# A change to a kernel

A Trainium2 kernel in raw Bass. Each change is traced through the code before it is run; then its result is given, and at the end why.

## The inputs

From the reference program:

~~~python
D_MODEL = 1024
BATCH = 1
SEQ = 512
DEPTH = 1
NSA_HEADS = 8
NSA_KV_HEADS = 2
NSA_HEAD_DIM = 64
NSA_GROUP = NSA_HEADS // NSA_KV_HEADS
NSA_WIDTH = NSA_HEADS * NSA_HEAD_DIM
CMP_BLOCK = 32
CMP_STRIDE = 16
SLC_BLOCK = 64
SLC_TOPK = 16
WINDOW = 512
Q_BLOCK = 128
FORCE_SCORE = 1e4
NEG_INF = -1e30
RWKV_HEADS = 8
RWKV_HEAD_DIM = 64
RWKV_WIDTH = RWKV_HEADS * RWKV_HEAD_DIM
DECAY_RANK = 64
ICLR_RANK = 64
VRES_RANK = 32
GATE_RANK = 128
LNX_EPS = 1e-5 * RWKV_HEAD_DIM
D_FF = 2816
CONV_WIDTH = 3
EPS = 1e-6
NSA_Q_COLS = NSA_WIDTH
NSA_KV_COLS = NSA_KV_HEADS * NSA_HEAD_DIM
NSA_GATE_COLS = NSA_HEADS * 3
RWKV_SPLITS = (RWKV_WIDTH, RWKV_WIDTH, RWKV_WIDTH, DECAY_RANK, ICLR_RANK, GATE_RANK)
RWKV_COLS = sum(RWKV_SPLITS)
MERGE_COLS = 2 * D_MODEL
IN_SPLITS = (NSA_Q_COLS, NSA_KV_COLS, NSA_KV_COLS, NSA_KV_COLS, NSA_KV_COLS, NSA_KV_COLS, NSA_KV_COLS, NSA_GATE_COLS, RWKV_COLS, MERGE_COLS)
IN_COLS = sum(IN_SPLITS)
N_ATT_GROUPS = 3
ATT_HEADS_PER_GROUP = 4
def setup_inputs(seed=0):
    out = dict(first_inputs(seed))
    for name, value in second_inputs(seed + 1).items():
        if name != "x":
            out[name + "_2"] = value
    return out
def setup_inputs(seed=0):
    import zlib
    import numpy as np
    out = dict(_drawn_inputs(seed))
    spreads = {}
    factors = {'qk_gain': 3.752,
     'rwkv_k_k': 14.975,
     'rwkv_ln_b': 3.709,
     'conv_b_2': 8.0,
     'mlstm_i_bias_2': 64.0,
     'ffn2_pre_g_2': 2.734,
     'ffn2_post_g_2': 3.935}
    for name, (base, spread) in spreads.items():
        noise = np.random.default_rng([zlib.crc32(name.encode()), seed]).standard_normal(out[name].shape)
        drawn = base * np.exp(spread * noise) if base else spread * noise
        out[name] = __import__('jax').numpy.asarray(drawn.astype(out[name].dtype))
    for name, factor in factors.items():
        out[name] = (out[name] * factor).astype(out[name].dtype)
    return out
~~~

## The kernel

This version passes the check below. Parts that the changes do not touch are left out, as marked.

~~~python
from contextlib import ExitStack
import numpy as np
import concourse.bass as bass
from concourse import mybir
F32 = mybir.dt.float32
F32R = mybir.dt.float32r
ACT = mybir.ActivationFunctionType
ALU = mybir.AluOpType
AX = mybir.AxisListType
T = 512
D = 1024
KD = D // 128
FF = 2816
KF = FF // 128
# ... lines 15 to 19 left out
A_UNITS = 11
R_TILES = 14
M_TILES = 16
# ... lines 23 to 46 left out
class Index:
    def __init__(self, at, turn=None, per=0):
        assert per % 2 == 0
        self.at, self.turn, self.per = at, turn, per
        self.slot = at % 2
    def value(self, more=0):
        n = self.at + more
        return n if self.turn is None else self.turn * self.per + n
    def half(self):
        n = self.at // 2
        return n if self.turn is None else self.turn * (self.per // 2) + n
    def __add__(self, n):
        return Index(self.at + n, self.turn, self.per)
def build_program(nc, io):
# ... lines 61 to 64 left out
    def sem(name):
        if name not in sems:
            sems[name] = ctx.enter_context(nc.semaphore(name))
        return sems[name]
    with ctx:
# ... lines 70 to 73 left out
        h_hi = sb("h_hi", [128, KD, T], F32R)
        h_lo = sb("h_lo", [128, KD, T], F32R)
# ... lines 76 to 81 left out
        rst = sb("rst", [128, T])
        stat4 = sb("stat4", [128, 2, TB])
        eps, lnx_eps = sel[:, 3:4], sel[:, 4:5]
        psum = ctx.enter_context(nc.psum_tensor("psum", [128, 8, 512], F32))
        z1 = ExitStack()
        zm = sb("zm", [128, R_TILES + M_TILES, T + 1], scope=z1)
# ... lines 88 to 212 left out
        p0 = psum[:, 0]
# ... lines 214 to 217 left out
        p5 = psum[:, 5]
# ... lines 219 to 223 left out
        def half(n):
            return slice(64 * n, 64 * n + 64)
# ... lines 226 to 276 left out
        def _(pool):
            def low_part(g):
                pool.wait_ge(sem("hi_ready"), g.value(1))
# ... lines 280 to 287 left out
            def residual(m, ks):
                for k in ks:
# ... lines 290 to 300 left out
        def _(pe):
            def mm(out, lhsT, rhs, start=True, stop=True):
                return pe.matmul(out, lhsT, rhs, start=start, stop=stop)
            def mm_hi(out, slot, k, hi, lo, start):
                a = w_hi[:, slot, tok(k)]
                mm(out, a, hi, start, False)
                mm(out, a, lo, False, False)
            def mm_lo(out, slot, k, hi, stop):
                return mm(out, w_lo[:, slot, tok(k)], hi, False, stop)
            def open_unit(g):
                pe.wait_ge(sem("hi_ready"), g.value(1))
            def open_low(g, n):
                pe.wait_ge(sem("lo_ready"), 2 * g.value() + n + 1)
            def open_bank(o):
                if o.at >= 2 or o.turn is not None:
                    pe.wait_ge(sem(f"freed{o.slot}"), o.half())
            def unit(g, o, hi, lo, ready=None, ks=range(8), start=0, stop=7):
                if ks[0] == 0:
                    open_unit(g)
                    if start == 0:
                        open_bank(o)
                for k in ks:
                    if ready:
                        pe.wait_ge(sem(ready[0]), ready[1] + k + 1)
                    mm_hi(psum[:, o.slot], g.slot, k, hi[:, k], lo[:, k], k == start)
                for k in ks:
                    if k % 4 == 0:
                        open_low(g, k // 4)
                    last = mm_lo(psum[:, o.slot], g.slot, k, hi[:, k], k == stop)
                if ks[-1] in (7, stop):
                    last.then_inc(sem("unit_used"), 1)
# ... lines 332 to 335 left out
            def first_unit(g, o, r, nset):
                open_unit(g)
                open_bank(o)
                for k in range(KD):
                    pe.wait_ge(sem("h_ready"), 8 * nset + k + 1)
                    mm_hi(psum[:, o.slot], g.slot, k, h_hi[:, k], h_lo[:, k], k == 0)
# ... lines 342 to 344 left out
                for k in range(KD):
                    if k % 4 == 0:
                        open_low(g, k // 4)
                    last = mm_lo(psum[:, o.slot], g.slot, k, h_hi[:, k], k == KD - 1)
                last.then_inc(sem("unit_used"), 1)
# ... lines 350 to 367 left out
            def nsa_unit(c):
                unit(Index(c), Index(c), h_hi, h_lo)
# ... lines 370 to 386 left out
            for g in range(NG):
                last = mm((p5, p4)[g][:, 0:64], hid_rep[half(1), g].rearrange("p q n -> p (q n)"), cmp_w2[half(1), 1])
# ... lines 389 to 398 left out
            pe.wait_ge(sem("freed0"), 6)
# ... lines 400 to 411 left out
            for n, bank in ((4, p5), (5, p6)):
# ... lines 413 to 428 left out
            unit(Index(14), Index(14), h_hi, h_lo, ks=range(0, 4))
# ... lines 430 to 468 left out
            def loop_part(t, piece):
                n, first, end = LOOP_PIECES[t % 4][piece]
                w, ks = loop_unit(t, n), range(first, end)
                if ks[0] == 0:
                    open_unit(w)
                    pe.wait_ge(sem(f"freed{(w + -1).slot}"), (w + -1).half() + 1)
                for k in ks:
                    mm_hi(p0, w.slot, k, h_hi[:, k], h_lo[:, k], k == 0)
                for k in ks:
                    if k % 4 == 0:
                        open_low(w, k // 4)
                    last = mm_lo(p0, w.slot, k, h_hi[:, k], k == 7)
                if ks[-1] == 7:
                    last.then_inc(sem("unit_used"), 1)
# ... lines 483 to 487 left out
            unit(Index(14), Index(14), h_hi, h_lo, ks=range(4, 8))
# ... lines 489 to 492 left out
            for t in range(16):
# ... lines 494 to 498 left out
                if t < 15:
                    nsa_scores(t + 1)
                loop_part(t, 1)
# ... lines 502 to 514 stand in the diff
            def merge_unit(c):
                w = Index(A_UNITS + c)
                unit(w, w, h_hi, h_lo)
            def lora_up(c):
                bank_w, bank_a, bank_g = ((p2, p3, p4), (p5, p6, p7))[c % 2]
                if c >= 2:
                    pe.wait_ge(sem("lora_taken"), c - 1)
                    pe.wait_ge(sem("lora_g_taken"), c - 1)
# ... lines 523 to 528 stand in the diff
            for i in range(4):
                pe.wait_ge(sem("head_squared"), i + 2)
# ... lines 531 to 544 stand in the diff
                    pe.wait_ge(sem("lora_g_taken"), 3)
                if i >= 2:
# ... lines 547 to 554 stand in the diff
                    pe.wait_ge(sem("wm_ready"), n)
                for q, src in enumerate((a_t[:, i], tmp[:, 2 * i], dw[:, i], zm[:, 8 + i])):
                    last = pe.transpose(p2[:, tok(q)], src[:, tok(c)], ident[:])
                last.then_inc(sem("tr_done"), 1)
            def chunk_scores(n):
                i = n // 4
                bt, kt, ar = a_t[:, i], dw[:, i], tmp[:, 2 * i:2 * i + 2]
                if n:
                    pe.wait_ge(sem("sc_ready"), n)
                for a, lhs in enumerate((bt, kt)):
                    for e in range(2):
                        for h in range(2):
                            out = (p3, p4)[h][half(e), 128 * a:128 * a + 128].rearrange("p (a n) -> p a n", a=2)
                            mm(out, lhs[half(h), chunk(n, e)], ar[half(h), :, chunk(n, e)])
                for e in range(2):
                    for h in range(2):
                        last = mm((p3, p4)[h][half(e), 256:320], ar[half(h), 0, chunk(n, e)], bt[half(h), chunk(n, e)])
                last.then_inc(sem("sc_mm"), 1)
            def chunk_values(n):
                pe.wait_ge(sem("sc_ready"), n + 1)
                pe.wait_ge(sem("tm_ready"), n + 1)
                k = n % 4
                for h in range(2):
                    for e in range(2):
                        last = mm(p2[half(e), half(h)], sc[k][half(e), h, 128:192], tm[k][half(e), 2, half(h)])
                last.then_inc(sem("akv_mm"), 1)
            def bank_of(p):
                return p7[:, 256 * p:256 * p + 256].rearrange("p (h a n) -> p h a n", h=2, a=2)
            def term_of(p, h, e):
                return p5[half(e), 128 * p + 64 * h:128 * p + 64 * h + 64]
# ... lines 585 to 617 left out
            def apply_near(n):
# ... lines 619 to 625 left out
                for p in range(2):
                    k = (n + p) % 4
                    for h in range(2):
                        for e in range(2):
                            last = mm((p5, p6)[p][half(e), 192 * h:192 * h + 192], inv[half(e), p, h], wm[k][half(e), h])
                last.then_inc(sem("power_mm"), 1)
            def apply_far(n):
                pe.wait_ge(sem("power_ready"), 3 * n + 4)
                pe.wait_ge(sem("inv_far"), n // 2 + 1)
                for p in range(2):
                    k = (n + p) % 4
                    for h in range(2):
                        for e in range(2):
                            last = mm((p5, p6)[p][half(e), 192 * h:192 * h + 128], inv[half(e), p, h],
                                      wm[k][half(e), h, 0:128])
                    last.then_inc(sem("solve_mm"), 1)
            def state_terms(n):
                if n:
                    pe.wait_ge(sem("y_done"), n // 2)
                for p in range(2):
                    k, o = (n + p) % 4, 256 * p
                    pe.wait_ge(sem("solved"), n + p + 1)
                    for kind in range(6):
                        for h in range(2):
                            for e in range(2):
                                r, f, bank = half(e), half(h), (p0, p1)[e]
# ... lines 652 to 658 left out
            def state_step(m):
                pe.wait_ge(sem("terms_ready"), m // 4 + 1)
                pe.wait_ge(sem("state_ready"), state_count(m))
                for h in range(2):
                    last = mm(p0[half(h), 0:64], pt[half(h), m // 2 % 2, m % 2], st[half(h), m % 8])
                last.then_inc(sem("state_mm"), 1)
            def outer_y(n):
                m = 2 * n + 3
                pe.wait_ge(sem("state_ready"), state_count(m))
                for p in range(2):
                    for e in range(2):
                        for h in range(2):
# ... lines 671 to 681 stand in the diff
                if n:
                    state_step(2 * n - 4)
                if more:
                    turn_chunk(n + 2)
# ... lines 686 to 688 left out
                if more:
                    chunk_scores(n + 2)
# ... lines 691 to 694 left out
                if more:
                    chunk_values(n + 2)
# ... lines 697 to 701 left out
                if more:
                    turn_chunk(n + 3)
                second(n, True)
                fourth(n, True)
                if more:
                    chunk_scores(n + 3)
                apply_far(n)
                state_terms(n)
                if more:
                    chunk_values(n + 3)
# ... lines 712 to 714 left out
            def pair_sums(i):
# ... lines 716 to 721 left out
                mm((p3, p5)[i % 2], blk64[:], zm[:, i, 0:T]).then_inc(sem("bonus_mm"), 1)
# ... lines 723 to 740 left out
            merge_unit(26)
# ... lines 742 to 745 left out
            merge_unit(27)
# ... lines 747 to 750 left out
            merge_unit(28)
            pair_spread(2)
            pair_spread(3)
            merge_unit(29)
            with pe.Fori(0, 4) as i:
                for c in range(2):
# ... lines 757 to 760 left out
                    for n in range(0, 8, 4):
                        bank = psum[:, g.slot] if n == 0 else psum[:, 2 + c]
                        for k in range(n, n + 4):
                            pe.wait_ge(sem("h_ready"), 8 + k + 1)
                            mm_hi(bank, g.slot, k, h_hi[:, k], h_lo[:, k], k == n)
                        open_low(g, n // 4)
                        for k in range(n, n + 4):
                            last = mm_lo(bank, g.slot, k, h_hi[:, k], k == n + 3)
                    last.then_inc(sem("unit_used"), 1)
            with pe.Fori(0, 4) as i:
                for c in range(2):
                    g = Index(FIRST["out1"] + c, i, 2)
                    unit(g, g, y_hi, y_lo, ("y_ready", 0))
            def ffn_mm(f, hset, up, down, o, stat=None):
                if stat is None:
                    first_unit(Index(FIRST[up]), Index(o), 6, hset)
                else:
                    unit(Index(FIRST[up]), Index(o), h_hi, h_lo, ("h_ready", 8 * hset))
                    stat_of_acc(stat)
                unit(Index(FIRST[up] + 1), Index(o + 1), h_hi, h_lo)
                with pe.Fori(0, KF - 1) as i:
                    for c in range(2):
                        unit(Index(FIRST[up] + 2 + c, i, 2), Index(o + 2 + c, i, 2), h_hi, h_lo)
                with pe.Fori(0, 4) as i:
                    for c in range(2):
                        for n in range(3):
                            unit(Index(FIRST[down] + 3 * c + n, i, 6), Index(o + 2 * KF + c, i, 2),
                                 hid_hi[:, 8 * n:], hid_lo[:, 8 * n:], ("hid_ready", KF * f + 8 * n),
                                 ks=range(8 if n < 2 else KF - 16),
# ... lines 790 to 794 left out
            unit(Index(FIRST["mix"] + 1), Index(162), h_hi, h_lo)
            for i in range(2):
                for q in range(2):
# ... lines 798 to 800 left out
                    def v_blocks(n):
                        slot = (162 + 11 * hh + 6 + n) % 2
                        pe.wait_ge(sem(f"freed{slot}"), (ou + 6 + n).half() + 1)
# ... lines 804 to 809 left out
                    def att_scores(r):
# ... lines 811 to 815 left out
                        for n in (1, 2):
                            last = mm(p5[:, tok(n - 1)], qk_st[:, n, tok(r)], qk_st[:, 3 + n, tok(r)])
# ... lines 818 to 838 left out
                    for c in range(1, 9):
                        unit(gu + c, ou + c, h_hi, h_lo)
# ... lines 841 to 845 left out
                    for r in range(4):
# ... lines 847 to 849 left out
                        unit(gu + c, ou + c, h_hi, h_lo, ks=range(k, k + 2))
                        att_turn(r)
                        unit(gu + c, ou + c, h_hi, h_lo, ks=range(k + 2, k + 4))
# ... lines 853 to 857 left out
                    unit(gu + 11, ou + 11, h_hi, h_lo)
                    att_back(3)
            pe.wait_ge(sem("row_a"), 4)
            for n, row in enumerate((c_row, em_row)):
                for b in range(TB):
                    last = mm(p5[:, 16 * n + 4 * b:16 * n + 4 * b + 4], row[0:4, tok(b)], ident[0:4, 0:4])
            last.then_inc(sem("row_turned"), 1)
            def mlstm_head(i, more):
                gu, ou = Index(238, i, 10), Index(206, i, 10)
                def val_blocks(n):
                    slot = n % 2
                    pe.wait_ge(sem(f"freed{slot}"), (ou + 4 + n).half() + 1)
# ... lines 870 to 897 left out
                for c in range(1, 10):
                    unit(gu + c, ou + c, h_hi, h_lo)
# ... lines 900 to 909 left out
                if more:
                    unit(gu + 10, ou + 10, h_hi, h_lo)
# ... lines 912 to 914 left out
            with pe.Fori(0, 2) as i:
                for j in range(2):
                    g = Index(FIRST["branch"] + 3 * j, i, 6)
                    open_unit(g)
                    for c in range(2):
                        pe.wait_ge(sem(f"freed_b{c}"), 2 * i + j + 4)
                        for k in range(4):
                            pe.wait_ge(sem("att_split"), k + 1)
                            mm_hi(psum[:, 2 + c], g.slot, 4 * c + k, ah_hi[:, k], ah_lo[:, k], k == 0)
                        open_low(g, c)
                        for k in range(4):
                            last = mm_lo(psum[:, 2 + c], g.slot, 4 * c + k, ah_hi[:, k], k == 3)
                    last.then_inc(sem("unit_used"), 1)
                    for c in range(2):
                        unit(g + 1 + c, Index(246 + 2 * j + c, i, 4), h_hi, h_lo, ("h_ready", 40))
            with pe.Fori(0, 4) as i:
                for c in range(2):
                    unit(Index(FIRST["out2"] + c, i, 2), Index(254 + c, i, 2), y2_hi, y2_lo, ("y_ready", 8))
# ... lines 933 to 936 left out
        def _(act):
            def high_part(g):
                act.wait_ge(sem(f"raw_in{g.slot}"), (g.half() + 1) * 16)
                if g.at >= 2 or g.turn is not None:
                    act.wait_ge(sem("unit_used"), g.value(-1))
                act.activation(w_hi[:, g.slot], raw[:, g.slot], ACT.Copy).then_inc(sem("hi_ready"), 1)
# ... lines 943 to 951 left out
            def round_x(gains, k):
                act.activation(h_hi[:, k], x[:, k], ACT.Copy, scale=col(gains, k)).then_inc(sem("rounded"), 1)
# ... lines 954 to 956 left out
            high_part(Index(0))
            for k in range(KD):
# ... lines 959 to 962 left out
                if k == 4:
                    high_part(Index(1))
# ... lines 965 to 972 left out
            high_part(Index(2))
            def square_u(n, m):
                act.wait_ge(sem(f"freed{m % 2}"), m // 2 + 1)
                return act.activation(sq_nsa[n], u[:, m], ACT.Square)
            for c in range(3, 10):
                high_part(Index(c))
# ... lines 979 to 990 left out
            high_part(Index(10))
# ... lines 992 to 994 left out
            high_part(Index(11))
# ... lines 996 to 999 left out
            high_part(Index(12))
# ... lines 1001 to 1003 left out
            high_part(Index(13))
# ... lines 1005 to 1008 left out
            high_part(Index(14))
# ... lines 1010 to 1013 left out
            high_part(Index(15))
# ... lines 1015 to 1035 left out
            def scale_part(n):
                w = Index(A_UNITS + n)
                act.wait_ge(sem(f"freed{w.slot}"), w.half() + 1)
# ... lines 1039 to 1042 left out
                act.activation(mix_part[n % 2], zm[:, n, 1:], ACT.Copy, scale=omm[:, n:n + 1])\
                    .then_inc(sem("pre_mixed"), 1)
            nsa_exp(0)
            high_part(Index(16))
            for t in range(16):
# ... lines 1048 to 1055 left out
                if t % 4 != 1:
                    high_part(loop_unit(t, unit_ended(t)) + 2)
# ... lines 1058 to 1061 left out
            act.activation(zm[0:64, 12, 0:T], zm[0:64, 12, 0:T], ACT.Tanh)
            act.activation(zm[:, 13, 0:T], zm[:, 13, 0:T], ACT.Sigmoid).then_inc(sem("rank_ready"), 1)
# ... lines 1064 to 1066 left out
            def lora_take(c):
                bank_w, bank_a = ((p2, p3), (p5, p6))[c % 2]
# ... lines 1069 to 1075 left out
            high_part(Index(A_UNITS + 18))
# ... lines 1077 to 1080 left out
            high_part(Index(A_UNITS + 19))
            lora_take(1)
            lora_take(2)
            decay(1)
            decay(2)
# ... lines 1086 to 1092 stand in the diff
                act.wait_ge(sem("tr_done"), n + 1)
                act.activation(tm[k][:, 0], p2[:, 0:128], ACT.Copy, scale=-1.0)
                act.activation(wm[k][:, :, 0:64], p2[:, 128:256].rearrange("p (h k) -> p h k", h=2), ACT.Copy)
# ... lines 1096 to 1107 left out
            def near_applied(n):
# ... lines 1109 to 1112 left out
                for p in range(2):
                    last = act.activation(wm_pair[n // 2 % 2][:, p, :, 0:128],
                                          (p5, p6)[p][:, 0:384].rearrange("p (h n) -> p h n", h=2)[:, :, 0:128], ACT.Copy)
# ... lines 1116 to 1121 stand in the diff
                if n < 14:
                    turned(n + 2)
                near_applied(n)
# ... lines 1125 to 1139 left out
            high_part(Index(A_UNITS + 28))
# ... lines 1141 to 1144 left out
            for c in (29, 30, 31):
                high_part(Index(A_UNITS + c))
            act.wait_ge(sem("rwkv_out"), 4)
            act.wait_ge(sem("unit_used"), 41)
            for k in range(KD):
                act.activation(h_hi[:, k], x[:, k], ACT.Copy).then_inc(sem("rounded"), 1)
            act.wait_ge(sem("freed0"), 21)
            act.wait_ge(sem("freed1"), 20)
            for n in range(4):
                v = zm[:, R_TILES + 4 * n:R_TILES + 4 * n + 4, 1:]
# ... lines 1155 to 1157 left out
            def round_y(yset, stage):
                with act.Fori(0, 4) as i:
                    for c in range(2):
# ... lines 1161 to 1163 left out
                        high_part(Index(FIRST[stage] + 2 + c, i, 2))
            def high_parts(first, count):
                with act.Fori(0, count // 2) as i:
                    for c in range(2):
                        high_part(Index(first + c, i, 2))
            def tile_hi(r, a, gains, o, i, c):
                ob = Index(o + c, i, 2)
                act.wait_ge(sem("acc_done"), 9 * a + 1 + 2 * i + c)
                wait_apart(f"freed{ob.slot}", ob.half() + 1, "x_back")
                xt = tile_of(x, 2 * i + c)
                act.activation(tile_of(h_hi, 2 * i + c), xt, ACT.Copy, scale=col(gains, 2 * i + c))\
                    .then_inc(sem("rounded"), 1)
                act.activation(sq[:, ob.slot], xt, ACT.Square).then_inc(sem("squared"), 1)
            def square_f(o, last, i, c):
                ob = Index(o + c, i, 2)
                act.wait_ge(sem("unit_used"), last.value(1))
                act.activation(sq[:, ob.slot], psum[:, ob.slot], ACT.Square).then_inc(sem("squared"), 1)
            def down_tiles(down, tile, tail=0):
                def body(i, left=24):
                    for c in range(2):
                        for n in range(3):
                            if 3 * c + n < left:
                                high_part(Index(FIRST[down] + 3 * c + n + 2, i, 6))
                        tile(Index(FIRST[down] + 3 * c + 2, i, 6), i, c)
                if tail:
                    with act.Fori(0, 3) as i:
                        body(i)
                    for c in range(2):
                        for n in range(3):
                            if 3 * c + n < 4:
                                high_part(Index(FIRST[down] + 18 + 3 * c + n + 2))
# ... lines 1195 to 1199 left out
            with act.Fori(0, 4) as i:
                for c in range(2):
                    high_part(Index(FIRST["out1"] + 2 + c, i, 2))
                    tile_hi(1, 0, "norm_ffn", 49, i, c)
            stat_root(1)
            def ffn_act(f, up, o):
                with act.Fori(0, KF) as i:
                    gb, ub = Index(o, i, 2), Index(o + 1, i, 2)
                    if f == 0:
                        for c in range(2):
# ... lines 1210 to 1213 left out
                            high_part(Index(FIRST[up] + 2 + c, i, 2))
                            if c == 0:
                                wait_apart(f"freed{ob.slot}", ob.half() + 1, "x_back")
                                act.activation(tmp[:, 2], tmp[:, 0], ACT.Silu).then_inc(sem("silu_done"), 1)
                    else:
                        act.wait_ge(sem(f"freed{gb.slot}"), gb.half() + 1)
                        act.activation(tmp[:, 2], tmp[:, 4], ACT.Silu).then_inc(sem("silu_done"), 1)
                        for c in range(2):
                            high_part(Index(FIRST[up] + 2 + c, i, 2))
# ... lines 1223 to 1243 left out
            high_part(Index(FIRST["mix"] + 2))
# ... lines 1245 to 1250 left out
            for i in range(2):
                for q in range(2):
# ... lines 1253 to 1262 left out
                    for c in range(9):
                        high_part(gu + c)
# ... lines 1265 to 1272 left out
                    for r in range(4):
# ... lines 1274 to 1278 left out
                        if r % 2:
                            high_part(gu + 9 + r // 2)
            act.wait_ge(sem("att_out"), 16)
            act.dma_start(sel4[:], io["sel4"]).then_inc(sem("sel4_in"), 16)
            with act.Fori(0, 4) as i:
                gu, ou = Index(238, i, 10), Index(206, i, 10)
                for c in range(8):
                    slot = c % 2
                    if c < 4:
                        high_part(gu + c + 2)
# ... lines 1289 to 1292 left out
                        act.wait_ge(sem(f"freed{slot}"), (ou + c).half() + 1)
                        act.activation(ml_qk[:, c], ml_qk[:, c], ACT.Silu).then_inc(sem("ml_q_ready"), 1)
                    if c >= 6:
                        act.wait_ge(sem(f"freed{slot}"), (ou + c).half() + 1)
                        act.activation(ml_o[:, c - 6], ml_o[:, c - 6], ACT.Sigmoid)
                    if c >= 4:
                        high_part(gu + c + 2)
# ... lines 1300 to 1324 left out
                high_part(gu + 10)
                high_part(gu + 11)
# ... lines 1327 to 1329 left out
            act.wait_ge(sem("unit_used"), FIRST["branch"])
            for k in range(KD):
                act.activation(h_hi[:, k], mo[:, k], ACT.Copy).then_inc(sem("rounded"), 1)
# ... lines 1333 to 1335 left out
            with act.Fori(0, 2) as i:
                for j in range(2):
                    g = Index(FIRST["branch"] + 3 * j + 2, i, 6)
                    high_part(g)
                    for c in range(2):
                        high_part(g + 1 + c)
# ... lines 1342 to 1344 left out
            with act.Fori(0, 4) as i:
                for c in range(2):
                    high_part(Index(FIRST["out2"] + 2 + c, i, 2))
# ... lines 1348 to 1355 left out
        def _(dve):
            def take(g, o, dst):
                dve.wait_ge(sem("unit_used"), g.value(1))
                dve.tensor_tensor(dst, psum[:, o.slot], rst[:], ALU.mult).then_inc(sem(f"freed{o.slot}"), 1)
            def norm_bank(g, o):
                dve.wait_ge(sem("unit_used"), g.value(1))
                dve.tensor_tensor(psum[:, o.slot], psum[:, o.slot], rst[:], ALU.mult)\
                    .then_inc(sem(f"normed{o.slot}"), 1)
            def low_h(hset, k, src):
                dve.wait_ge(sem("rounded"), 8 * hset + k + 1)
                dve.tensor_tensor(h_lo[:, k], src[:, k], h_hi[:, k].bitcast(F32), ALU.subtract)\
                    .then_inc(sem("h_ready"), 1)
            def rms_rstd(r):
                dve.wait_ge(sem("stat_root"), r + 1)
                dve.reciprocal(rst[:], p3).then_inc(sem("stat_rstd"), 1)
# ... lines 1371 to 1375 left out
            def low_x(nset, gains, k):
                dve.wait_ge(sem("rounded"), 8 * nset + k + 1)
                dve.scalar_tensor_tensor(h_lo[:, k], x[:, k], col(gains, k), h_hi[:, k].bitcast(F32),
                                         ALU.mult, ALU.subtract).then_inc(sem("h_ready"), 1)
            dve.memset(zm[:, 0:R_TILES, 0:1], 0.0).then_inc(sem("zero_col"), 1)
# ... lines 1381 to 1394 left out
            def take_zm(c):
                w = Index(A_UNITS + c)
                take(w, w, zm[:, c, 1:])
# ... lines 1398 to 1401 left out
            dve.wait_ge(sem("freed0"), 3)
            dve.wait_ge(sem("freed1"), 3)
# ... lines 1404 to 1427 left out
            for q in range(4):
                rows_q = slice(32 * q, 32 * q + 32)
                dve.tensor_copy(v_cmp[rows_q, q], (p5, p4)[q % 2][rows_q, 0:64])
# ... lines 1431 to 1446 left out
            dve.scalar_tensor_tensor(u[:, 6], u[:, 6], gain[:, 1:2], p5, ALU.mult, ALU.mult)
# ... lines 1448 to 1531 left out
            def mix_previous(n):
                dve.wait_ge(sem("pre_mixed"), n + 1)
                dve.scalar_tensor_tensor(zm[:, n, 0:T], zm[:, n, 0:T], col("mu", n), mix_part[n % 2],
# ... lines 1535 to 1541 left out
            def take_loop(t):
                w = loop_unit(t, unit_ended(t))
                dve.wait_ge(sem("unit_used"), w.value(1))
                dve.tensor_tensor(zm[:, w.at - A_UNITS, 1:], p0, rst[:], ALU.mult).then_inc(sem(f"freed{w.slot}"), 1)
            for t in range(16):
# ... lines 1547 to 1550 left out
                if 1 <= t <= R_TILES:
                    mix_previous(t - 1)
                if t < 15:
                    nsa_max(t + 1)
# ... lines 1555 to 1560 stand in the diff
            dve.wait_ge(sem("prep"), 2)
            dve.memset(keep[:, ::64], 0.0).then_inc(sem("prep"), 1)
            dve.wait_ge(sem("zero_col"), 1)
            dve.wait_ge(sem("freed0"), 14)
            dve.wait_ge(sem("freed1"), 13)
# ... lines 1566 to 1574 stand in the diff
                    .then_inc(sem("kk_made"), 1)
            def gate_take(c):
                dve.wait_ge(sem("lora_done"), c + 1)
                dve.tensor_copy(g_t[:, c], (p4, p7)[c % 2]).then_inc(sem("lora_g_taken"), 1)
            def decay_scan(i):
# ... lines 1580 to 1585 stand in the diff
            dve.wait_ge(sem("head_root"), 2)
            dve.tensor_scalar(rs[:, 0:32], rs[:, 0:32], 1e-12, None, ALU.max).then_inc(sem("prep"), 1)
            dve.wait_ge(sem("prep"), 4)
            dve.reciprocal(rs[:, 0:32], rs[:, 0:32]).then_inc(sem("head_rstd"), 1)
            dve.wait_ge(sem("omm_ready"), 1)
            KEYS_AT, PAIR_AT = (4, 7, 12, 17), (10, 15, 20, 22)
            def keys_of(i):
# ... lines 1593 to 1598 left out
                dve.tensor_tensor(tmp[:, 2 * i + 1], zm[:, i, 0:T], x[:, 4 + i], ALU.mult).then_inc(sem("prep"), 1)
                dve.tensor_copy(l_end[:, i], x[:, 4 + i, 63::64])
                dve.wait_ge(sem("prep"), KEYS_AT[i] + 1)
                dve.tensor_tensor(kh, kh, zm[:, 4 + i, 0:T], ALU.mult).then_inc(sem("prep"), 1)
                dve.wait_ge(sem("prep"), KEYS_AT[i] + 3)
                dve.scalar_tensor_tensor(zm[:, i, 0:T], zm[:, i, 0:T], col("r_k", i), kh, ALU.mult, ALU.mult)
            def pair_ready(i):
# ... lines 1606 to 1612 left out
                dve.wait_ge(sem("prep"), PAIR_AT[i] + 1)
                dve.tensor_tensor(a_t[:, i], a_t[:, i], dw[:, i], ALU.mult).then_inc(sem("prep"), 1)
                dve.tensor_tensor(ac[:, :, 1:], ac[:, :, 1:], lc[:, :, 0:63], ALU.mult)
# ... lines 1616 to 1641 stand in the diff
                dve.tensor_tensor(sc[k].rearrange("p h (a n) -> p h a n", a=5),
                                  psum[:, 3:5, 0:320].rearrange("p h (a n) -> p h a n", a=5),
                                  kinds[:, 0:5, 0:64].unsqueeze(1).to_broadcast([128, 2, 5, 64]), ALU.mult)
# ... lines 1645 to 1658 left out
            def next_power(n, j):
                dve.wait_ge(sem("power_mm"), 7 * (n // 2) + (2, 3, 6, 7)[j])
                ins = dve.tensor_tensor(inv[:], inv[:], p5[:, 0:256].rearrange("p (c h n) -> p c h n", c=2, h=2),
# ... lines 1662 to 1670 left out
            def far_applied(n):
                for p in range(2):
                    dve.wait_ge(sem("solve_mm"), n + p + 1)
                    dve.tensor_copy(wm[(n + p) % 4][:, :, 0:128],
                                    (p5, p6)[p][:, 0:384].rearrange("p (h n) -> p h n", h=2)[:, :, 0:128])\
# ... lines 1676 to 1690 left out
            def next_state(m):
                dve.wait_ge(sem("state_mm"), state_count(m))
                dve.scalar_tensor_tensor(st[:, m % 8 + 1], p0[:, 0:64], l_end[:, m // 8, m % 8:m % 8 + 1],
# ... lines 1694 to 1696 left out
                dve.wait_ge(sem("y_mm"), n // 2 + 1)
                dve.tensor_tensor(y, y, p1[:, 0:256], ALU.add).then_inc(sem("y_done"), 1)
            dve.memset(st[:, 0], 0.0).then_inc(sem("state_ready"), 1)
# ... lines 1700 to 1705 stand in the diff
                first_power(n)
                if n:
                    next_state(2 * n - 4)
# ... lines 1709 to 1739 left out
            def bonus(i):
                dve.wait_ge(sem("bonus_mm"), i + 1)
                dve.tensor_tensor(zm[:, i, 0:T], (p3, p5)[i % 2], zm[:, 8 + i, 0:T], ALU.mult)\
# ... lines 1743 to 1746 left out
            def normed_y(i):
# ... lines 1748 to 1754 left out
                dve.scalar_tensor_tensor(y, y, col("ln_b", i), zm[:, i, 0:T], ALU.add, ALU.add)\
# ... lines 1756 to 1762 left out
            take_merge(26)
# ... lines 1764 to 1771 left out
            take_merge(27)
# ... lines 1773 to 1776 left out
            take_merge(28)
            take_merge(29)
# ... lines 1779 to 1785 left out
            with dve.Fori(0, 4) as i:
                for c in range(2):
                    g = Index(FIRST["proj"] + c, i, 2)
                    dve.wait_ge(sem("unit_used"), g.value(1))
                    dve.tensor_tensor(tmp[:, 2 * c], psum[:, g.slot], tile_of(zm, R_TILES + 2 * i + c)[:, 1:],
                                      ALU.mult).then_inc(sem(f"freed{g.slot}"), 1)
                    dve.tensor_tensor(tmp[:, 2 * c + 1], psum[:, 2 + c], tile_of(zm, R_TILES + 8 + 2 * i + c)[:, 1:],
# ... lines 1793 to 1797 left out
            def add_to_x(stage, o, r, a, nset, gains, per_unit=1):
                dve.memset(acc[:], 0.0).then_inc(sem("acc_done"), 1)
                with dve.Fori(0, 4) as i:
                    for c in range(2):
                        ob = Index(o + c, i, 2)
                        dve.wait_ge(sem("unit_used"),
                                    Index(FIRST[stage] + per_unit * (c + 1) - 1, i, 2 * per_unit).value(1))
                        xt = tile_of(x, 2 * i + c)
                        dve.tensor_tensor(xt, xt, psum[:, ob.slot], ALU.add).then_inc(sem(f"freed{ob.slot}"), 1)
                        dve.wait_ge(sem("rounded"), 8 * nset + 2 * i + c + 1)
                        dve.scalar_tensor_tensor(tile_of(h_lo, 2 * i + c), xt, col(gains, 2 * i + c),
                                                 tile_of(h_hi, 2 * i + c).bitcast(F32),
# ... lines 1810 to 1816 left out
            def ffn_dve(f, up, o):
                with dve.Fori(0, KF) as i:
                    gb, ub = Index(o, i, 2), Index(o + 1, i, 2)
                    if f == 0:
                        for c in range(2):
# ... lines 1822 to 1828 left out
                            dve.scalar_tensor_tensor(tmp[:, c, 2:], psum[:, ob.slot, 0:T - 2],
                                                     col("ffn_conv", c + 2 * i), tmp[:, c, 2:],
                                                     ALU.mult, ALU.add).then_inc(sem(f"freed{ob.slot}"), 1)
                        dve.wait_ge(sem(f"freed{ub.slot}"), ub.half() + 1)
                    else:
                        take(Index(FIRST[up], i, 2), gb, tmp[:, 4])
                        take(Index(FIRST[up] + 1, i, 2), ub, tmp[:, 1])
                        dve.wait_ge(sem(f"freed{ub.slot}"), ub.half() + 1)
# ... lines 1837 to 1843 left out
            def f_tiles(stage, o, r, a, gains, factor, per_unit):
                dve.memset(acc[:], 0.0).then_inc(sem("acc_done"), 1)
                with dve.Fori(0, 4) as i:
                    for c in range(2):
                        ob = Index(o + c, i, 2)
                        dve.wait_ge(sem("unit_used"),
                                    Index(FIRST[stage] + per_unit * (c + 1) - 1, i, 2 * per_unit).value(1))
# ... lines 1851 to 1853 left out
                        dve.tensor_scalar(tile_of(tmp, 2 * i + c), psum[:, ob.slot], col(gains, 2 * i + c), factor,
                                          ALU.mult, ALU.mult).then_inc(sem(f"freed{ob.slot}"), 1)
                post_rstd(r, a - 1)
                for c in range(2):
                    ob = Index(o + 6 + c)
                    dve.wait_ge(sem(f"freed{ob.slot}"), ob.half() + 1)
# ... lines 1860 to 1872 left out
            dve.wait_ge(sem("unit_used"), FIRST["mix"] + 1)
            dve.wait_ge(sem("consts2_in"), 96)
            dve.memset(zero_row, 0.0)
            dve.tensor_tensor(rows[0:4, 1], psum[32:36, 1], rst[32:36], ALU.mult).then_inc(sem("row_u"), 1)
            dve.tensor_tensor(rows[0:4, 3], psum[0:4, 1], rst[0:4], ALU.mult).then_inc(sem("freed1"), 1)
            dve.wait_ge(sem("row_u"), 1)
            dve.tensor_scalar(rows[0:4, 0], rows[0:4, 1], par_if[0:4, 1:2], None, ALU.add).then_inc(sem("row_v"), 1)
            dve.wait_ge(sem("freed1"), 81)
# ... lines 1881 to 1908 left out
            for i in range(2):
                for q in range(2):
# ... lines 1911 to 1913 left out
                    def rope_it(c):
                        dve.wait_ge(sem(f"freed{(ou + c).slot}"), (ou + c).half() + 1)
# ... lines 1916 to 1929 left out
                    def att_max(r):
# ... lines 1931 to 1936 left out
                        dve.tensor_tensor_reduce(out=att_p[:, r % 2, 512:768], in0=p5[:, 0:256],
# ... lines 1938 to 1952 left out
                    for c in range(9):
# ... lines 1954 to 1956 left out
                        else:
                            g, o = gu + c, ou + c
                            dve.wait_ge(sem("unit_used"), g.value(1))
                            dve.tensor_tensor(dst.rearrange("p (r m) -> p r m", r=4), by_residue(psum[:, o.slot]),
                                              by_residue(rst[:]), ALU.mult).then_inc(sem(f"freed{o.slot}"), 1)
# ... lines 1962 to 1983 left out
            dve.tensor_copy(ml_cols[:], p5[:, 0:32]).then_inc(sem("row_v"), 1)
            dve.wait_ge(sem("sel4_in"), 16)
            with dve.Fori(0, 4) as i:
# ... lines 1987 to 1989 left out
                for c in range(4):
# ... lines 1991 to 1994 left out
                    for n in (1, 2, 3):
# ... lines 1996 to 2001 left out
                        else:
                            ins.then_inc(sem(f"freed{slot}"), 1)
# ... lines 2004 to 2050 left out
            with dve.Fori(0, 2) as i:
                for j in range(2):
                    for c in range(2):
# ... lines 2054 to 2056 left out
                        dve.wait_ge(sem("unit_used"), g.value(1))
                        dve.tensor_tensor(tmp[:, 2 * c], psum[:, ob.slot], tile_of(gates, 8 + m), ALU.mult)\
                            .then_inc(sem(f"freed{ob.slot}"), 1)
# ... lines 2060 to 2113 left out
def _layout(a):
# ... lines 2115 to 2117 left out
    q, kc, vc, ks, vs, kw, vw, gl, rw, mg = (w[:, at[n]:at[n + 1]] for n in range(10))
# ... lines 2119 to 2179 left out
    half = 16
# ... lines 2181 to 2199 left out
~~~

## The check

Each version is built for the chip and then run in the instruction-level simulator with its race detector on. The run must end, and the outputs must be finite and agree with the reference within bounds. A version can fail by a data race, a semaphore race, a deadlock, NaN or inf, wrong values, a read of memory that it has not written, or a refusal by the build. The simulator fills memory that was never written with NaN and refuses most reads of bytes that still belong to an earlier tile.

## Change 1, to the kernel above

~~~diff
--- before.py
+++ after.py
@@ -502,13 +502,12 @@
                 nsa_pv(t)
             loop_last = Index(A_UNITS + 16)
             open_unit(loop_last)
-            pe.wait_ge(sem(f"freed{(loop_last + -1).slot}"), (loop_last + -1).half() + 1)
             for k in range(8):
-                mm_hi(p0, loop_last.slot, k, h_hi[:, k], h_lo[:, k], k == 0)
+                mm_hi(p5, loop_last.slot, k, h_hi[:, k], h_lo[:, k], k == 0)
             for k in range(8):
                 if k % 4 == 0:
                     open_low(loop_last, k // 4)
-                last = mm_lo(p0, loop_last.slot, k, h_hi[:, k], k == 7)
+                last = mm_lo(p5, loop_last.slot, k, h_hi[:, k], k == 7)
             last.then_inc(sem("unit_used"), 1)
             nsa_back(15)
             pe.wait_ge(sem("nsa_out"), 16)
@@ -523,6 +522,7 @@
                 mm(bank_w, lora[0:64, 0, tok(c)], zm[0:64, 12, 0:T])
                 mm(bank_a, lora[64:128, 0, tok(c)], zm[64:128, 12, 0:T])
                 mm(bank_g, lora[:, 1, tok(c)], zm[:, 13, 0:T]).then_inc(sem("lora_done"), 1)
+            merge_unit(17)
             pe.wait_ge(sem("lora_in"), 16)
             pe.wait_ge(sem("rank_ready"), 1)
             lora_up(0)
@@ -531,14 +531,14 @@
                 for b in range(TB):
                     last = mm(p7[:, 8 * i + 2 * b:8 * i + 2 * b + 2], tmp[:, 2 * i + 1, tok(b)], sel[:, 0:2])
             last.then_inc(sem("head_sum"), 1)
-            merge_unit(17)
+            merge_unit(18)
             pe.wait_ge(sem("head_root"), 2)
             lora_up(1)
             lora_up(2)
-            merge_unit(18)
+            merge_unit(19)
             lora_up(3)
             for i in range(4):
-                merge_unit(19 + i)
+                merge_unit(20 + i)
                 pe.wait_ge(sem("head_rstd"), 2)
                 if i == 0:
                     pe.wait_ge(sem("lora_taken"), 3)
@@ -547,8 +547,7 @@
                     pe.wait_ge(sem("kk_normed"), i - 1)
                 last = spread_heads((p3, p4)[i % 2], rs, 8 * i)
                 last.then_inc(sem("head_spread"), 1)
-            for c in (23, 24, 25):
-                merge_unit(c)
+            merge_unit(24)
             def turn_chunk(n):
                 i, c = n // 4, n % 4
                 if n:
@@ -671,11 +670,19 @@
                             o = 128 * p + 64 * e
                             last = mm(p1[half(h), o:o + 64], st[half(h), (2 * n + 2 * p + e) % 8], gt[half(h), p, e])
                 last.then_inc(sem("y_mm"), 1)
+            def merge_part(c, ks):
+                w = Index(A_UNITS + c)
+                unit(w, w, h_hi, h_lo, ks=ks)
             pe.wait_ge(sem("prepared"), 4)
-            for n in range(2):
-                turn_chunk(n)
-                chunk_scores(n)
-                chunk_values(n)
+            turn_chunk(0)
+            chunk_scores(0)
+            merge_part(25, range(0, 4))
+            chunk_values(0)
+            merge_part(25, range(4, 6))
+            turn_chunk(1)
+            chunk_scores(1)
+            merge_part(25, range(6, 8))
+            chunk_values(1)
             for n in range(0, 16, 2):
                 more = n < 14
                 square(n, False)
@@ -1086,7 +1093,7 @@
             high_part(Index(A_UNITS + 20))
             lora_take(3)
             decay(3)
-            for c in range(21, 28):
+            for c in range(21, 27):
                 high_part(Index(A_UNITS + c))
             def turned(n):
                 k = n % 4
@@ -1116,6 +1123,7 @@
                 last.then_inc(sem("power_ready"), 1)
             turned(0)
             turned(1)
+            high_part(Index(A_UNITS + 27))
             for n in range(0, 16, 2):
                 squares(n, False)
                 fourths(n, False)
@@ -1555,6 +1563,9 @@
                 if t % 4 in (0, 3):
                     take_loop(t)
                 nsa_mix(t)
+            loop_last = Index(A_UNITS + 16)
+            dve.wait_ge(sem("unit_used"), loop_last.value(1))
+            dve.tensor_tensor(zm[:, 16, 1:], p5, rst[:], ALU.mult).then_inc(sem(f"freed{loop_last.slot}"), 1)
             dve.wait_ge(sem("nsa_out"), 16)
             dve.tensor_copy(kinds[64:128, :, 0:64], kinds[64:128, :, 64:128]).then_inc(sem("prep"), 1)
             dve.memset(keep, 1.0).then_inc(sem("prep"), 1)
@@ -1566,9 +1577,6 @@
             def take_merge(c):
                 w = Index(A_UNITS + c)
                 take(w, w, zm[:, c, 1:])
-            loop_last = Index(A_UNITS + 16)
-            dve.wait_ge(sem("unit_used"), loop_last.value(1))
-            dve.tensor_tensor(zm[:, 16, 1:], p0, rst[:], ALU.mult).then_inc(sem(f"freed{loop_last.slot}"), 1)
             dve.wait_ge(sem("mixed"), R_TILES)
             for i in range(4):
                 dve.tensor_scalar(tmp[:, 2 * i], zm[:, 4 + i, 0:T], col("k_k", i), None, ALU.mult)\
@@ -1580,6 +1588,7 @@
                 dve.wait_ge(sem("lora_taken"), i + 1)
                 dve.tensor_tensor_scan(x[:, 4 + i], keep, dw[:, i], 0.0, ALU.mult, ALU.add)\
                     .then_inc(sem("decay_sum"), 1)
+            take_merge(17)
             dve.wait_ge(sem("prep"), 3)
             gate_take(0)
             decay_scan(0)
@@ -1616,26 +1625,25 @@
                 dve.wait_ge(sem("prep"), PAIR_AT[i] + 2)
                 dve.tensor_tensor(dw[:, i], dw[:, i], key_part[i % 2], ALU.mult).then_inc(sem("prepared"), 1)
             keys_of(0)
-            take_merge(17)
+            take_merge(18)
             for c in (1, 2):
                 gate_take(c)
                 decay_scan(c)
             keys_of(1)
-            take_merge(18)
+            take_merge(19)
             gate_take(3)
             decay_scan(3)
-            take_merge(19)
+            take_merge(20)
             pair_ready(0)
-            take_merge(20)
+            take_merge(21)
             keys_of(2)
             pair_ready(1)
-            take_merge(21)
+            take_merge(22)
             keys_of(3)
             pair_ready(2)
-            take_merge(22)
+            take_merge(23)
             pair_ready(3)
-            for c in (23, 24, 25):
-                take_merge(c)
+            take_merge(24)
             def masked(n):
                 k = n % 4
                 dve.wait_ge(sem("sc_mm"), n + 1)
@@ -1700,6 +1708,7 @@
             masked(0)
             values(0)
             masked(1)
+            take_merge(25)
             values(1)
             for n in range(0, 16, 2):
                 more = n < 14
~~~

### Trace

1. Hunks in order.
 - PE `loop_last`: drops the wait on `freed0`; output moves from p0 to p5.
 - PE `merge_unit(17)` moves ahead of `lora_up(0)`; 18, 19 and 20+i each move one place earlier; `merge_unit(24)` stands alone.
 - PE `merge_part(25, …)` splits unit 36 into ks 0-3, 4-5 and 6-7 between the first two chunks.
 - ACT: `high_part` of A_UNITS+27 moves behind `turned(1)`.
 - DVE: the `loop_last` take reads p5 and moves ahead of the `nsa_out` wait; `take_merge(17)` to `(24)` each move earlier; `take_merge(25)` goes between `masked(1)` and `values(1)`.

2. Numbers. `Index(A_UNITS + 16)` is 27, slot 1, half 13. Merge c is unit 11+c: 17 is 28 (slot 0), 18 is 29 (slot 1), 24 is 35, 25 is 36 (slot 0), 27 is 38. The taking of unit n is increment n//2+1 of `freed{n%2}`.

3. The removed wait was `freed0 >= 14`, the taking of unit 26 out of p0. Who now writes p0 next? `merge_unit(17)` is unit 28, and `open_bank` waits `freed0 >= 28//2 = 14`. The same count guards p0, so the removal leaves p0 covered.

4. Is p5 free when `loop_last` starts, and untouched by `nsa_back(15)`? The bodies of `nsa_scores`, `nsa_pv` and `nsa_back` are left out. The only new accesses on show are the matmuls and the DVE read. The read waits `unit_used >= 28`, and that increment sits on the last matmul. Engine-attached increments fire on completion, as the Trainium skill's PSUM page states, so the write-read pair is ordered. The NSA side stays open.

5. Next printed writer of p5: `lora_up(1)` has bank_w = p5 and no wait of its own for c < 2. On PE it follows `merge_unit(18)`, unit 29, whose `open_bank` waits `freed1 >= 14`. Increments of `freed1` come from units 1, 3, …, 25 (13 of them) and then 27. The 14th is exactly the p5 take. `lora_up(0)` uses p2, p3, p4, the head sums p7 and merge 17 p0. That hazard is ordered by count.

6. The take now stands before `nsa_out`. Can DVE block PE? PE reaches `loop_last` after `nsa_pv(15)`, with nothing printed in between that needs a later DVE instruction. Weights 27 come from the ACT loop: twelve `high_part` calls with +2 over units 15..26 produce 17..28. `nsa_back(15)` needs at most `nsa_mix(15)` from the printed DVE order, which precedes the take. No cycle appears. Later `freed1 >= 13` is met by 14 increments from one in-order engine.

7. The destination zm[:, 16] is written earlier than before. Whether some NSA scratch is a view of it stands in the left-out allocation lines. The printed loop writes zm tiles up to 15 through `take_loop`, and `mix_previous` uses tiles 0..13. No printed line touches tile 16 there.

8. `merge_unit(17)` needs hi 29 by count (`g.value(1)`), meaning weights 28, made at the end of the ACT loop once `unit_used >= 27`. ACT then runs 29 (needs 28 units used) and 30 (needs 29 used, which is merge 17). Merge 17 now precedes `lora_up(0)`, so this is met earlier. `merge_unit(18)` sits before the `head_root` wait; ACT issues `high_part(A_UNITS + 18)` before `lora_take(1)`, and `head_sum` is already raised by then.

9. Could the shifted DVE takes form a cycle with the spreads?
 - `merge_unit(19)`, unit 30, needs `freed0 >= 15`: take 17, now before `gate_take(0)`.
 - `lora_up(3)` needs `lora_taken` and `lora_g_taken` at 2: `gate_take(1)` precedes take 19.
 - `merge_unit(20)`, unit 31, needs `freed1 >= 15`: take 18, after `keys_of(0)`. Does `keys_of(0)` need `head_spread`? In the passing version merge 19 needed take 17, also after `keys_of(0)`, and the first spread came after merge 19; so it cannot need that spread.
 - `merge_unit(21)`, unit 32, needs `freed0 >= 16`: take 19, after `keys_of(1)`. The passing version put take 18, needed by merge 20 before spread 1, at the same point.
 - merge 22 needs take 20, before `pair_ready(0)`; merge 23 needs take 21, after `pair_ready(0)`, whose spread 0 follows merge 20.
 - merge 24 (35) needs `freed1 >= 17`: take 22, after `pair_ready(1)`; spread 1 follows merge 21. Take 23 follows `pair_ready(2)`, whose spread follows merge 22.
 Every edge points backwards in PE order.

10. ACT weights: parts 32..37 wait `unit_used` 31..36. Part 37 needs 36, reached by merge 24 (unit 35). Had part 38 stayed in front of `turned(0)`, it would need 37 units, hence merge 25. It moved behind `turned(1)`. PE before the final piece of merge 25 needs `turned(0)` (`tm_ready` 1), `values(0)` (`wm_ready` 1) and `masked(0)` (`sc_ready` 1), all available. Part 38 then waits for 37, raised before `chunk_values(1)`. `chunk_values(1)` needs `tm_ready` from `turned(1)`, issued before part 38.

11. Split unit: ks 0-3 opens weights, bank (`freed0 >= 18`, take 23) and low half 0; k == 0 starts the accumulation. ks 4-5 opens low half 1 at k = 4. ks 6-7 opens nothing more, since the half of 4-7 is already waited for. Only `ks[-1] == 7` increments `unit_used`: 3 and 5 are not in (7, 7). No product is missed or doubled.

12. Does interleaved work disturb p0's partial sum? `turn_chunk`, `chunk_scores` and `chunk_values` write p2, p3, p4. A start clears the bits of its own bank only, so p0's bits survive. The next writer of p0 is `state_terms(0)` after `solved >= 1`. The exact increment of `solved` is not fully printed, but the solving chain includes `far_applied(0)` on DVE, behind take 25, and the DVE wait for `solve_mm` precedes it.

13. DVE order `masked(1)`, take 25, `values(1)`: `masked(1)` needs `sc_mm` 2, issued before the last piece of merge 25; `chunk_values(1)` needs from DVE only `sc_ready` 2. No cycle. zm[:, 25] held live data through the chunk loop before, so it is not loop scratch. `merge_unit(26)`, unit 37, needs `freed1 >= 18`: take 24. The later `unit_used` 41 still equals 11+30.

14. Weighing: all printed counts, banks and deadlock paths hold. The riskiest new access is `loop_last` into p5. Its later reuse is closed by `freed1 >= 14` in `merge_unit(18)`; its earlier and concurrent NSA use is in unseen lines. If that side fails, a data race would come first. The forecast is that it passes.

Verdict before the run: it passes the check (chance of passing: 77 in 100).

### Result

The version passed the check. It also gave the right result on a Trainium2 chip.

## Why change 1 passed

A near version failed with a data race:

~~~text
PsumBankConflict: PSUM bank conflict (core 0): PE WRITE(psum) and the earlier DVE READ(psum) both use PSUM bank 0, partitions 0-31, and nothing orders them: the earlier instruction is DVE instruction #393 and engine PE is only synchronized with DVE instructions through #392.
Prior Instruction I-11151 : DVE TensorTensor wait:S[unit_used]>=28 out=[dt.float32@zm_set+8209:[[15390, 128], [1, 512]]] in=[dt.float32@psum_set:[[4096, 128], [1, 512]], dt.float32@rst_set:[[512, 128], [1, 512]]] op=AluOpType.mult  update:S[freed1]++1
[cut]
~~~

From that version to this one:

~~~diff
--- before.py
+++ after.py
@@ -503,11 +503,10 @@
             loop_last = Index(A_UNITS + 16)
             open_unit(loop_last)
-            pe.wait_ge(sem(f"freed{(loop_last + -1).slot}"), (loop_last + -1).half() + 1)
             for k in range(8):
-                mm_hi(p0, loop_last.slot, k, h_hi[:, k], h_lo[:, k], k == 0)
+                mm_hi(p5, loop_last.slot, k, h_hi[:, k], h_lo[:, k], k == 0)
             for k in range(8):
                 if k % 4 == 0:
                     open_low(loop_last, k // 4)
-                last = mm_lo(p0, loop_last.slot, k, h_hi[:, k], k == 7)
+                last = mm_lo(p5, loop_last.slot, k, h_hi[:, k], k == 7)
             last.then_inc(sem("unit_used"), 1)
             nsa_back(15)
@@ -1567,5 +1566,5 @@
             loop_last = Index(A_UNITS + 16)
             dve.wait_ge(sem("unit_used"), loop_last.value(1))
-            dve.tensor_tensor(zm[:, 16, 1:], p0, rst[:], ALU.mult).then_inc(sem(f"freed{loop_last.slot}"), 1)
+            dve.tensor_tensor(zm[:, 16, 1:], p5, rst[:], ALU.mult).then_inc(sem(f"freed{loop_last.slot}"), 1)
             dve.wait_ge(sem("nsa_out"), 16)
             dve.tensor_copy(kinds[64:128, :, 0:64], kinds[64:128, :, 64:128]).then_inc(sem("prep"), 1)
~~~

The place most likely to break is the taking of unit 27. The loop units from 15 on share p0, but `take_loop` and the `loop_last` take count on `freed{slot}` by index parity. The bank read therefore need not match the semaphore raised.

In the near version the take of unit 27 read p0 and raised `freed1`. The change moves `merge_unit(17)` (unit 28, p0) directly after `nsa_out` and ahead of `lora_up(0)`. Its `open_bank` waits `freed0` >= 14, which is only the take of unit 26. Nothing ordered its write after that read. The message names this pair: a PE write to bank 0 against the DVE TensorTensor that waits `unit_used` >= 28, reads psum from bank 0 and raises `freed1`.

With `mm_hi(p5, ...)`, `mm_lo(p5, ...)` and the read of `p5`, unit 27 no longer uses p0, so `freed0` >= 14 is sufficient for unit 28. The next printed writer of p5, `lora_up(1)`, follows `merge_unit(18)` on PE. That unit is 29 and waits `freed1` >= 14, the take of unit 27 itself.

In the kernel before the change, `merge_unit(17)` stood behind the `head_squared` waits, likely fed by DVE work issued after the take. The rule comes from the code and the message: what PE has waited for, directly or through other engines, must cover the bank's last reader. The Trainium skill's PSUM page likewise asks for guarding by bank and quadrant.

The trace in hindsight. The forecast was right. Steps 3 and 5 decided it: `freed0` >= 14 covers p0 once unit 27 has left it, and the 14th increment of `freed1` (units 1 to 25 give 13, then unit 27) covers the p5 read before `lora_up(1)`. Steps 4 and 7 left the NSA use of p5 and any scratch view of zm tile 16 to left-out lines, and step 12 leaned on a `solved` increment not fully printed. The clean simulator run shows no such conflict, and the chip run gave the right result. Step 3 did not spell out that unit 27 in p0, raising `freed1`, would have raced with the moved `merge_unit(17)`.

To carry over. When a matmul unit is moved earlier past other waits, list the last reader of its PSUM bank and check that the semaphore it waits on is the one that reader raises, or that another wait still ahead of it covers that reader, especially where bank and semaphore slot are chosen separately.
